# A change to a kernel

A Trainium2 kernel in Tile for eight cores. Each change is traced through the code before it is run; then its result is given, and at the end why.

## The inputs

From the reference program:

~~~python
D_MODEL = 1024
BATCH = 1
SEQ = 256
DEPTH = 2
MIX_A = 512
SGU_GROUPS = 4
SGU_DG = MIX_A // SGU_GROUPS
CHUNK = 128
N_Q_HEADS = 8
N_KV_HEADS = 2
HEAD_DIM = 64
GQ = N_Q_HEADS // N_KV_HEADS
MIX_B = N_Q_HEADS * HEAD_DIM
MIX_WIDTH = MIX_A + MIX_B
WINDOW = 128
BLOCK = 128
N_BUCKETS = 32
MAX_DISTANCE = 128
D_FF = 2816
IN_COLS = 2 * MIX_A + MIX_B + 2 * N_KV_HEADS * HEAD_DIM
EPS = 1e-6
NEG_INF = -1e30
kernel_name = "hybrid_sgu_swa_macaron_encoder"
_drawn_inputs = setup_float32
def setup_float32(seed: int = 0) -> dict:
    key = jax.random.key(0)
    ks = jax.random.split(key, 20)
    f = jnp.float32
    nrm = lambda k, shape, scale: jax.random.normal(k, shape, f) * scale
    gain = lambda k, shape: 1.0 + 0.05 * jax.random.normal(k, shape, f)
    return {
        "x": jax.random.normal(ks[0], (BATCH, SEQ, D_MODEL), f),
        "ffn1_norm": gain(ks[1], (DEPTH, D_MODEL)),
        "ffn1_w_in": nrm(ks[2], (DEPTH, D_MODEL, 2 * D_FF), D_MODEL ** -0.5),
        "ffn1_w_out": nrm(ks[3], (DEPTH, D_FF, D_MODEL), D_FF ** -0.5),
        "mix_norm": gain(ks[4], (DEPTH, D_MODEL)),
        "w_mix_in": nrm(ks[5], (DEPTH, D_MODEL, IN_COLS), D_MODEL ** -0.5),
        "sgu_norm": gain(ks[6], (DEPTH, MIX_A)),
        "sgu_w": nrm(ks[7], (DEPTH, SGU_GROUPS, CHUNK, CHUNK), 0.5 * CHUNK ** -0.5),
        "sgu_b": gain(ks[8], (DEPTH, SGU_GROUPS, CHUNK)),
        "q_norm": gain(ks[9], (DEPTH, HEAD_DIM)),
        "k_norm": gain(ks[10], (DEPTH, HEAD_DIM)),
        "sink": nrm(ks[11], (DEPTH, N_Q_HEADS), 0.5),
        "rel_bias": nrm(ks[12], (N_BUCKETS, N_Q_HEADS), 0.5),
        "w_mix_out": nrm(ks[13], (DEPTH, MIX_WIDTH, D_MODEL), MIX_WIDTH ** -0.5),
        "ffn2_norm": gain(ks[14], (DEPTH, D_MODEL)),
        "ffn2_w_in": nrm(ks[15], (DEPTH, D_MODEL, 2 * D_FF), D_MODEL ** -0.5),
        "ffn2_w_out": nrm(ks[16], (DEPTH, D_FF, D_MODEL), D_FF ** -0.5),
    }
def setup_float32(seed=0):
    import zlib
    import numpy as np
    out = dict(_drawn_inputs(seed))
    spreads = {}
    factors = {'sgu_norm': 3.929, 'q_norm': 8.0, 'k_norm': 8.0, 'sink': 8.0}
    for name, (base, spread) in spreads.items():
        noise = np.random.default_rng([zlib.crc32(name.encode()), seed]).standard_normal(out[name].shape)
        drawn = base * np.exp(spread * noise) if base else spread * noise
        out[name] = __import__('jax').numpy.asarray(drawn.astype(out[name].dtype))
    for name, factor in factors.items():
        out[name] = (out[name] * factor).astype(out[name].dtype)
    return out
def setup_inputs():
    return {k: jnp.asarray(v).astype(jnp.bfloat16) for k, v in setup_float32(0).items()}
~~~

## The kernel

This version passes the check below. Parts that the changes do not touch are left out, as marked.

~~~python
import math
import ml_dtypes
import numpy as np
from concourse import mybir
import concourse.bass as bass
BF = mybir.dt.bfloat16
HF = mybir.dt.float16
F32 = mybir.dt.float32
A = mybir.AluOpType
AF = mybir.ActivationFunctionType
AX = mybir.AxisListType
ET = mybir.EngineType
G8 = [list(range(8))]
ALL = ("core_a", "core_b", "hbm")
D = 1024
EPS = 1e-6
GC = math.sqrt(2.0 / math.pi)
EHI = float(ml_dtypes.bfloat16(EPS / D))
ELO = float(ml_dtypes.bfloat16(EPS / D - EHI))
# ... lines 20 to 26 stand in the diff
        "sgu_norm": (None, ALL),
        "sgu_w": (None, ("core_a", "core_b"), None, None),
        "sgu_b": (None, ("core_a", "core_b"), None),
        "sink": (None, ALL),
        "rel_bias": (None, ALL),
    }
def _bucket(rel):
# ... lines 34 to 48 left out
def kernel(tc, ins, outs):
    nc = tc.nc
    PE, V, S, P = nc.tensor, nc.vector, nc.scalar, nc.gpsimd
    x, out = ins["x"], outs[0]
    const_d = nc.inline_tensor(_consts(), name="k_consts")
    vskew = nc.dram_tensor("vskew", [128, 512], BF, kind="Internal")
    with (
        tc.sbuf_pool(name="wp", bufs=1) as wp,
        tc.sbuf_pool(name="rp", bufs=1) as rp,
        tc.sbuf_pool(name="sb", bufs=1) as sb,
        tc.sbuf_pool(name="sb2", bufs=2) as sb2,
# ... lines 60 to 72 stand in the diff
        idhalf = wp.tile([128, 128], HF, name="idhalf")
        identf = wp.tile([128, 128], F32, name="identf")
        ident2 = wp.tile([128, 128], F32, name="ident2")
        ones = wp.tile([128, 128], BF, name="ones")
        onesh = wp.tile([128, 64], HF, name="onesh")
        blk = wp.tile([128, 128], BF, name="blk")
        ehi = wp.tile([8, 128], BF, name="ehi")
        elo = wp.tile([8, 128], BF, name="elo")
        eps1 = wp.tile([128, 1], F32, name="eps1")
        eps2 = wp.tile([128, 1], F32, name="eps2")
        xa = [wp.tile([128, 1024], BF, name=f"xa{h}") for h in range(2)]
# ... lines 84 to 96 stand in the diff
        gqr = wp.tile([2, 64], BF, name="gqr")
        gkr = wp.tile([2, 64], BF, name="gkr")
        gqk2 = wp.tile([2, 2, 64], F32, name="gqk2")
        gqkc = wp.tile([128, 2], F32, name="gqkc")
        gs = wp.tile([128, 2, 64], BF, name="gs")
        snk = wp.tile([128, 2], BF, name="snk")
        relc = wp.tile([33, 1], BF, name="relc")
        bias = [[wp.tile([128, 258], BF, name=f"bias{l}{h}") for h in range(2)] for l in range(2)]
        vb16 = wp.tile([128, 512], BF, name="vb16")
        wz = vb16
        zz = [wp.tile([128, 256], HF, name=f"zz{h}") for h in range(2)]
        mk = wp.tile([1, 1], F32, name="mk")
        wq = []
        def pbank(shape, dt, name, tag):
            n = 2048 // (4 if dt == F32 else 2)
            t = ps.tile([128, n], dt, name=name, tag=tag)
            v = t[0 : shape[0], 0 : math.prod(shape[1:])]
            return v if len(shape) == 2 else v.rearrange("p (a b) -> p a b", b=shape[2])
        def dep(a, b):
# ... lines 116 to 152 stand in the diff
            ld_mix(0)
            for f, l in ((2, 0), (1, 1)):
                ld_in(f, l)
                ld_out(f, l)
            ld_mix(1)
            ld_in(2, 1)
            ld_out(2, 1)
            S.dma_start(out=xa[0][:], in_=x[0, 0:128, :])
            S.dma_start(out=grow[0:8, :], in_=ins["ffn1_norm"][0, :].rearrange("(s p) -> s p", p=128))
# ... lines 162 to 172 stand in the diff
            P.dma_start(out=relc[0:32, :], in_=ins["rel_bias"][:, :])
            P.dma_start(out=grow[9:11, :], in_=ins["mix_norm"][:, :])
            P.dma_start(out=grow[11:13, :], in_=ins["ffn2_norm"][:, :])
            P.dma_start(out=gqr[:], in_=ins["q_norm"][:, :])
            P.dma_start(out=gkr[:], in_=ins["k_norm"][:, :])
            V.memset(wz[:], 0.0)
# ... lines 179 to 192 left out
            P.tensor_scalar(out=ident2[:], in0=identf[:], scalar1=2.0, scalar2=None, op0=A.mult)
            V.tensor_scalar(out=idhalf[:], in0=identf[:], scalar1=0.5, scalar2=None, op0=A.mult)
            with tc.collective(replica_groups=G8, shared_outs=shared, sems=len(shared)) as cc:
                sem_i = [0]
                def xchg(dst, src, **kw):
                    s = cc.sems[sem_i[0]]
                    sem_i[0] += 1
                    inc = cc.remote_dma_broadcast_einops(dst, src, remote_sem=s, **kw)
                    cc.wait_inc(s, inc, acquire=[dst])
                def a2a(dst, src):
                    xchg(dst[:], src[:], rearrange="R p S f -> S p R f")
                def mark():
                    return P.memset(mk[:], 0.0)
                def ag(dst, src, pat="R p f -> S p R f"):
                    xchg(dst[:], src[:], repeat=pat)
                xin, rows, ss0 = [None, None], [None, None], [None, None]
                xold, xg = [None, None], [None, None]
                xin0 = [wp.tile([128, 8, 128], HF, name=f"xin0{h}") for h in range(2)]
                def init_half(h):
                    pts = [pbank([128, 4, 128], BF, name=f"pt{h}{c}", tag=(("o0", "o1"), ("t", "g"))[h][c]) for c in range(2)]
                    if h == 0:
                        pgc = pbank([128, 8], BF, name="pgc", tag="st")
                        PE.transpose(pgc[:], grow[0:8, :], ident[0:8, 0:8])
                        V.tensor_copy(gcol[:, 0:8], pgc[:])
                    for r in range(8):
                        PE.transpose(pts[r // 4][:, r % 4, :], xa[h][:, 128 * r : 128 * r + 128], ident[:])
                    sq = sb.tile([128, 1024], BF, name="sq0", tag="po0")
                    ss0[h] = sb.tile([128, 1], F32, name="ss0", tag=f"ss0{h}")
                    S.activation(sq[:], xa[h][:], AF.Square, accum_out=ss0[h][:])
                    if h:
                        for r in range(4, 8):
                            S.activation(xin0[h][:, r, :], pts[1][:, r - 4, :], AF.Copy, scale=gcol[:, r : r + 1])
                    for c in range(2 - h):
                        V.tensor_tensor(out=xin0[h][:, 4 * c : 4 * c + 4, :], in0=pts[c][:], in1=gcol[:, 4 * c : 4 * c + 4].unsqueeze(2).to_broadcast([128, 4, 128]), op=A.mult)
                    xin[h] = xin0[h]
                pend = [[], []]
                def warm(tag, n, c=512):
                    t = pbank([128, 512], F32, name="warm", tag=tag)
                    for _ in range(n):
                        PE.matmul(t[:, 0:c], ident[:], wz[:, 0:c], start=True, stop=True)
                NEXT = {9: 11, 11: 8, 8: 10, 10: 12}
                def flush(h, n=9):
                    for _ in range(n):
                        if pend[h]:
                            pend[h].pop(0)()
                def bc_mm(h, o):
                    if rows[h] is None:
                        PE.matmul(o, ss0[h][:].to_broadcast([128, 128]), identf[:], start=True, stop=True)
                    else:
                        PE.matmul(o, ones[0:8, :], rows[h][:], start=True, stop=True)
                def rstd1(src, name, scale, eps):
                    t = sb.tile([128, src.shape[-1]], F32, name="ln" + name, tag="ln" + name)
                    S.activation(t[:], src, AF.Ln, scale=scale, bias=eps[:])
                    return t
                def rstd2(o, t):
                    S.activation(o, t[:], AF.Exp, scale=-0.5)
                def rstd(o, src, name, scale, eps):
                    rstd2(o, rstd1(src, name, scale, eps))
                def ffn_norm(h):
                    pbc = pbank([128, 128], F32, name="pbc", tag="st")
                    bc_mm(h, pbc[:])
                    ibc = sb2.tile([128, 128], HF, name="ibc", tag=f"ibc{h}")
# ... lines 255 to 282 stand in the diff
                            ibc = ffn_norm(h)
# ... lines 284 to 298 stand in the diff
                    uu = sb.tile([128, 3, 128], HF, name="uu", tag="uu")
                    hh = sb2.tile([128, 3, 128], HF, name="hh", tag="hh")
                    rn = (128, 128, 96)
                    pgs = (pg[:, 0, :], pg[:, 1, :], pg2[:])
                    pus = (pu[:, 0, :], pu1[:] if send else pu[:, 1, :], pu2[:])
                    def at(t, i):
                        return t[0 : rn[i], i, :]
                    def e(i):
                        S.activation(at(ee, i), at(gg, i), AF.Exp, scale=-1.0)
                    def n(i):
                        S.activation(at(ee, i), at(ee, i), AF.Ln, bias=1.0)
                    def g(i):
                        S.activation(at(sl, i), at(ee, i), AF.Exp, scale=-1.0)
                    def u(i):
                        V.tensor_tensor(out=at(uu, i), in0=pus[i], in1=ibc[0 : rn[i], :], op=A.mult)
                    def w(i):
                        V.tensor_tensor(out=at(sl, i), in0=at(sl, i), in1=at(gg, i), op=A.mult)
                    def o(i):
                        V.tensor_tensor(out=at(hh, i), in0=at(sl, i), in1=at(uu, i), op=A.mult)
                        if send:
                            send(i, at(hh, i))
                    for i in range(3):
                        V.tensor_tensor(out=at(gg, i), in0=pgs[i], in1=ibc[0 : rn[i], :], op=A.mult)
                    for fn, i in ((e, 0), (e, 1), (n, 0), (e, 2), (g, 0), (n, 1), (n, 2), (g, 1), (g, 2)):
                        fn(i)
                    for fn, i in ((w, 0), (u, 0), (u, 1), (o, 0), (w, 1), (mid, 3), (o, 1), (mid, 2), (u, 2), (w, 2), (o, 2)):
# ... lines 325 to 330 stand in the diff
                    o1 = pbank([128, 4, 128], F32, name="o1", tag="o1")
                    for k in range(3):
                        n = (128, 128, 96)[k]
                        for d in range(8):
                            o = (o0, o1)[d // 4]
                            PE.matmul(o[:, d % 4, :], w[0:n, k, 128 * d : 128 * d + 128], hh[0:n, k, :], start=(k == 0 and d % 4 == 0), stop=(k == 2 and d % 4 == 3))
                        if k == 1:
                            mid()
                    po = sb.tile([128, 8, 128], HF, name="po", tag=f"po{h}")
# ... lines 340 to 353 stand in the diff
                    return sq
                def stats(h, st, sq, gi):
                    xn = xold[h]
                    prow = pbank([1, 128], F32, name="prow", tag="st")
                    PE.matmul(prow[:], ones[:, 0:1], sq[:], start=True, stop=True)
                    row = sb.tile([1, 128], BF, name="row", tag=f"row{h}")
# ... lines 360 to 366 stand in the diff
                        ng = NEXT[gi]
                        xg[h] = sb2.tile([128, 128], F32, name="xgn", tag=f"xg{h}")
                        P.tensor_scalar(out=xg[h][:], in0=xn[:], scalar1=gcol[:, ng : ng + 1], scalar2=None, op0=A.mult)
                    xin[h], rows[h] = rg[st][h], rs[st][h]
                def reduce_to_next(h, st, gi):
                    box = []
                    def part1():
                        red = pbank([128, 128], F32, name="red", tag="red")
                        for s in range(8):
                            PE.matmul(red[:], idhalf[:], ra[st][h][:, s, :], start=(s == 0), stop=(s == 7))
                        box.append(red)
                    return [part1, lambda: finish_half(h, st, box[0], gi), lambda: box.append(next_x(h, box[0])), lambda: stats(h, st, box[1], gi)]
# ... lines 379 to 381 left out
                def do_ffn(f, l, st, gi, extra=()):
                    for h in range(2):
                        flush(h)
                        hhs[h] = ffn_in(h, f, l, lambda n: flush(1 - h, 1) if len(pend[1 - h]) == n else None)
                        if extra:
                            extra.pop(0)()
                        ffn_out(h, f, l, st, lambda: flush(1 - h))
# ... lines 389 to 397 stand in the diff
                        flush(h)
                        if bcs[h] is None:
                            bcs[h] = ffn_norm(h) if h else None
                        ffn_in(h, f, l, ibc=bcs[h], send=lambda i, t, h=h: xchg(rh[i][h][:], t, repeat="R p f -> S p R f"))
                        if h == 0:
                            bcs[1] = ffn_norm(1)
                        fin[h] = pbank([128, 128], F32, name="fin", tag=("o0", "o1")[h])
                        PE.matmul(fin[h][:], xold[h][:], ident2[:], start=True, stop=False)
                    for h in range(2):
                        red = fin[h]
                        for k in range(3):
                            for r in range(8):
                                PE.matmul(red[:], rh[k][h][:, r, :], w[0 : (128, 128, 96)[k], k, r, :], start=False, stop=(k == 2 and r == 7))
                        xs = sb.tile([128, 128], BF, name="xsf", tag=f"xsf{h}")
                        ev = V.tensor_scalar(out=xs[:], in0=red[:], scalar1=0.5, scalar2=None, op0=A.mult)
                        ag(rg[st][h], xs)
                    for h in range(2):
                        i = nc.sync.dma_start(out=out[0, 128 * h : 128 * h + 128, :], in_=rg[st][h][:].rearrange("p a b -> p (a b)"))
                        if h == 0:
                            dep(i, ev)
                def do_mix(l, st, gi):
                    pqk, pz, pzu, pss, sm, sqk, qkT, vbt, iv, ibc, pexp, den, psc, red = ([None] * 2 for _ in range(14))
                    tt, sg, yy, rv = ([None] * 2 for _ in range(4))
# ... lines 421 to 423 left out
                    def head_mm(h, i):
                        if i:
                            bc_mm(h, sm[h][:, 0:128])
                        else:
                            PE.matmul(sm[h][:, 128:129], rows[h][:], ones[0:8, 0:1], start=True, stop=True)
# ... lines 429 to 432 left out
                    def head_ex(h, i):
                        if i:
                            ibc[h] = sb.tile([128, 128], HF, name="ibcm", tag=f"ibc{h}")
# ... lines 436 to 439 left out
                    def pqk_mm(h):
                        pqk[h] = pbank([128, 128], F32, name="pqk", tag=("g", "u")[h])
                        pz[h] = pbank([128, 192], F32, name="pz", tag=("u2", "t")[h])
                        pzu[h] = pbank([64, 128], F32, name="pzu", tag=("t", "u2")[h])
                        sm[h] = pbank([128, 132], F32, name="sm", tag=("o0", "o1")[h])
                        pss[h] = pbank([128, 128], F32, name="pss", tag=("o1", "o0")[h])
                        for r in range(8):
                            PE.matmul(pqk[h][:, 0:128], wm[l][:, r, 0:128], xin[h][:, r, :], start=(r == 0), stop=(r == 7))
                        sqk[h] = sb.tile([128, 128], BF, name="sqk", tag=f"sqk{h}")
                        S.activation(sqk[h][:], pqk[h][:, 0:128], AF.Square)
                    def pss_mm(h, i):
                        q = pss[h]
                        if i:
                            PE.matmul(q[:], blk[:], sqk[h][:], start=False, stop=True)
                        else:
                            PE.matmul(q[:], ehi[:], rows[h][:], start=True, stop=False)
                            PE.matmul(q[:], elo[:], rows[h][:], start=False, stop=False)
                    def pz_mm(h, c):
                        for r in range(4 * c, 4 * c + 4):
                            PE.matmul(pz[h][:, 0:192], xin[h][:, r, :], wm[l][:, r, 192:384], start=(r == 0), stop=(r == 7))
# ... lines 460 to 500 left out
                    def ssv(h):
                        y = yy[h]
                        ssvs[h] = sb.tile([128, 1], F32, name="ssv", tag=f"ssv{h}")
                        junk = sb.tile([128, 128], BF, name="junk", tag="junk")
                        V.scalar_tensor_tensor(out=junk[:], in0=y[:, 0:128], scalar=1.0, in1=y[:, 0:128], op0=A.mult, op1=A.mult, accum_out=ssvs[h][:])
# ... lines 506 to 508 left out
                    def vn(h):
                        vns[h] = sb.tile([128, 64], HF, name="vn", tag=f"vn{h}")
                        V.scalar_tensor_tensor(out=vns[h][:], in0=yy[h][:, 0:64], scalar=rv[h][:], in1=gs[:, l, :], op0=A.mult, op1=A.mult)
                    psgs = [None] * 2
                    def gate_b(h):
                        psg = psgs[h] = pbank([64, 128], F32, name="psg", tag="st")
                        PE.matmul(psg[:], ones[0:1, 0:64], brow[:, l, :], start=True, stop=False)
                    def gate_w(h):
                        PE.matmul(psgs[h][:], vns[h][:], wsT[l][:], start=False, stop=True)
                    def gate2(h):
                        cs = sb.tile([64, 128], HF, name="cs", tag=f"cs{h}")
                        V.tensor_tensor(out=cs[:], in0=psgs[h][:], in1=yy[h][0:64, 128:256], op=A.mult)
                        ag(rcs[st][h], cs)
                    def att_b(h):
                        psc[h] = pbank([128, 257], F32, name="psc", tag=("red", "g")[h])
                        PE.matmul(psc[h][:], ident[:], bias[l][h][:, 0:257], start=True, stop=False)
                    def scores(h, bs):
                        for b in bs:
                            PE.matmul(psc[h][:, 128 * b : 128 * b + 128], qkT[h][:, 0, :], qkT[b][:, 1, :], start=False, stop=(b == 1))
                    def att_m(h):
                        nm = nms[h] = sb.tile([128, 1], F32, name="nm", tag=f"nm{h}")
                        V.tensor_reduce(out=nm[:], in_=psc[h][:], axis=AX.X, op=A.min)
                    def att_e(h):
                        nm = nms[h]
                        pexp[h] = sb.tile([128, 257], HF, name="pexp", tag=f"pexp{h}")
                        den[h] = sb.tile([128, 1], F32, name="den", tag=f"den{h}")
                        S.activation(pexp[h][:], psc[h][:], AF.Exp, bias=nm[:], scale=-1.0, accum_out=den[h][:])
                    rdens = [None, None]
                    rb, pdg, ppT, pT, pao = [None] * 2, [None] * 2, [None] * 2, [None] * 2, [None] * 2
                    def att_x(h):
                        ppT[h] = pbank([128, 2, 128], HF, name="ppT", tag=("t", "u")[h])
                        for b in range(2):
                            PE.transpose(ppT[h][:, b, :], pexp[h][:, 128 * b : 128 * b + 128], identh[:])
                    def att_t(h):
                        pT[h] = sb.tile([128, 2, 128], HF, name="pT", tag=f"pT{h}")
# ... lines 544 to 547 left out
                    def att_d(h):
                        rden = rdens[h]
                        pdg[h] = sb.tile([128, 128], HF, name="pdg", tag=f"pdg{h}")
                        V.tensor_scalar(out=pdg[h][:], in0=identh[:], scalar1=rden[:], scalar2=None, op0=A.mult)
                    def att_b2(h):
                        pr = pbank([64, 128], F32, name="pr", tag=("red", "g")[h])
                        PE.matmul(pr[:], onesh[:], pdg[h][:], start=True, stop=True)
                        rb[h] = sb.tile([64, 128], HF, name="rb", tag=f"rb{h}")
                        S.activation(rb[h][:], pr[:], AF.Copy)
                    def att_p(h):
                        pao[h] = pbank([64, 128], F32, name="pao", tag=("o0", "o1")[h])
                        for b in range(2):
                            PE.matmul(pao[h][:], vbt[b][:], pT[h][:, b, :], start=(b == 0), stop=(b == 1))
                    def att_o(h):
                        ca = sb.tile([64, 128], HF, name="ca", tag=f"ca{h}")
# ... lines 563 to 568 stand in the diff
                        else:
                            first = False
                        src = (rcs, rca)[i][st][h]
                        for r in range(8):
                            PE.matmul(red[h][:], wmo[l][:, i, r, :], src[:, r, :], start=(first and r == 0), stop=(not first and r == 7))
# ... lines 574 to 579 stand in the diff
                    head_mm(0, 0)
                    head_ln(0, 0)
                    pss_mm(0, 0)
                    pss_mm(0, 1)
                    nrm(0)
                    head_mm(0, 1)
# ... lines 586 to 589 left out
                    flush(1, 3)
# ... lines 591 to 594 left out
                    flush(1)
# ... lines 596 to 603 left out
                    warm("st", 1)
# ... lines 605 to 609 left out
                    warm("st", 1)
# ... lines 611 to 635 left out
                    warm("o0", 1)
                    att_x(0)
                    warm("o0", 1)
# ... lines 639 to 648 left out
                    warm("o1", 3)
# ... lines 650 to 673 left out
                    pend[0] = tail(0)
                    flush(0, 2)
# ... lines 676 to 680 left out
                    flush(0)
                    warm("u2", 2)
                    pend[1] = [lambda: mout(1, 0)] + tail(1)
                    late.append(1)
                pset = []
                def setup_res():
                    for i in range(2):
                        V.scalar_tensor_tensor(out=gqk2[:, i, :], in0=gqr[:], scalar=-0.125, in1=gkr[:], op0=A.mult, op1=A.mult)
                    init_half(1)
                    pv = pbank([128, 512], F32, name="pv", tag="st")
                    PE.matmul(pv[:], relc[:].to_broadcast([33, 128]), cst[:], start=True, stop=True)
                    S.activation(vb16[:], pv[:], AF.Copy, scale=-1.0)
                    P.dma_start(out=vskew[:, :], in_=vb16[:])
                    def rest():
                        px = pbank([128, 528], BF, name="px", tag="red")
                        for h in range(2):
                            PE.transpose(px[:, 128 * h : 128 * h + 128], xo[h][:], ident[:])
                        PE.transpose(px[:, 512:525], grow[:], ident[0:13, 0:13])
                        for l in range(2):
                            PE.transpose(px[:, 256 + 128 * l : 384 + 128 * l], wsn[:, l, :], ident[:])
                        pq = pbank([128, 2], F32, name="pq", tag="u2")
                        PE.transpose(pq[:], gqk2[:].rearrange("l a b -> l (a b)"), identf[0:2, 0:2])
                        for h in range(2):
# ... lines 704 to 709 stand in the diff
                        for h in range(2):
                            xg[h] = sb2.tile([128, 128], F32, name=f"xg{h}", tag=f"xg{h}")
                            P.tensor_scalar(out=xg[h][:], in0=xold[h][:], scalar1=gcol[:, 9:10], scalar2=None, op0=A.mult)
                        for l in range(2):
                            for h in range(2):
                                P.tensor_scalar(out=bias[l][h][:, 256:257], in0=snk[:, l : l + 1], scalar1=-1.0, scalar2=None, op0=A.mult)
                        for h in range(2):
                            P.dma_start(out=bias[0][h][:, 0:256], in_=bass.AP(vskew, 255 - 128 * h, [[511, 128], [1, 256]]))
                    pset.append(rest)
                def setup_mix():
                    pset[0]()
                warm("red", 4)
                init_half(0)
# ... lines 723 to 735 stand in the diff
~~~

## The check

Each version is built for the chip and then run in the instruction-level simulator with its race detector on. The run must end, and the outputs must be finite and agree with the reference within bounds. A version can fail by a data race, a semaphore race, a deadlock, NaN or inf, wrong values, a read of memory that it has not written, or a refusal by the build. The simulator fills memory that was never written with NaN and refuses most reads of bytes that still belong to an earlier tile. Tile gives a tile its slot at its first write; tiles of one tag take their slots in the order in which the code first writes them, while other ready work may be reordered; a deadlock over slots is found when the kernel is built. The race detector takes semaphore waits and drains, with what follows from them, as order. Queue order serves between TensorE's matmuls and transposes, except in the row-tile case below; on another engine it does not order a compute instruction's write after an earlier compute instruction's read, whatever the distance. It also counts as data races, when nothing orders them, two engines on one PSUM bank and 32-partition quadrant, reads included; two matmuls from different row tiles of one tiling mode into one bank and quadrant; and two Pool instructions in which different Q7 cores both read or both write the same 16 partitions, the cores being counted from each operand's start partition. A wait on an engine's compute instruction covers its earlier compute instructions. Most reads of SBUF or PSUM bytes last written under another tensor's name are refused, padding included.

## Change 1, to the kernel above

~~~diff
--- before.py
+++ after.py
@@ -20,7 +20,7 @@
 FF = ((1, 0), (2, 0), (1, 1), (2, 1))
 def input_shard_spec():
     return {
-        "ffn1_w_out": (None, ALL, None),
+        "ffn1_w_out": (None, None, ALL),
         "w_mix_out": (None, None, ALL),
         "mix_norm": (None, ALL),
         "ffn2_norm": (None, ALL),
@@ -60,13 +60,14 @@
         tc.psum_pool(name="ps", bufs=1) as ps,
     ):
         pid = nc.sync.partition_id()
-        ra = {s: [rp.tile([128, 8, 128], HF, name=f"ra{s}{h}") for h in range(2)] for s in (0, 2, 3)}
+        ra = {s: [rp.tile([128, 8, 128], HF, name=f"ra{s}{h}") for h in range(2)] for s in (2,)}
         rcs = {s: [rp.tile([64, 8, 128], HF, name=f"rcs{s}{h}") for h in range(2)] for s in (1, 4)}
         rca = {s: [rp.tile([64, 8, 128], HF, name=f"rca{s}{h}") for h in range(2)] for s in (1, 4)}
-        rh = [[rp.tile([(128, 128, 96)[k], 8, 128], HF, name=f"rh{k}{h}") for h in range(2)] for k in range(3)]
+        rhs = {s: [[rp.tile([(128, 128, 96)[k], 8, 128], HF, name=f"rh{s}{k}{h}") for h in range(2)] for k in range(3)] for s in (0, 3, 5)}
+        rh = rhs[5]
         rg = [[rp.tile([128, 8, 128], HF if s < 5 else BF, name=f"rg{s}{h}") for h in range(2)] for s in range(6)]
         rs = [[rp.tile([8, 128], BF, name=f"rs{s}{h}") for h in range(2)] for s in range(5)]
-        shared = [t[:] for grp in (*ra.values(), *rcs.values(), *rca.values(), *rh, *rg, *rs) for t in grp]
+        shared = [t[:] for grp in (*ra.values(), *rcs.values(), *rca.values(), *rhs[0], *rhs[3], *rhs[5], *rg, *rs) for t in grp]
         cst = wp.tile([33, 512], BF, name="cst")
         ident = wp.tile([128, 128], BF, name="ident")
         identh = wp.tile([128, 128], HF, name="identh")
@@ -84,13 +85,14 @@
         xo = [wp.tile([128, 128], BF, name=f"xo{h}") for h in range(2)]
         grow = wp.tile([13, 128], BF, name="grow")
         gcol = wp.tile([128, 13], F32, name="gcol")
+        gcolh = wp.tile([128, 13], F32, name="gcolh")
         wg, wu, wo = {}, {}, {}
         for f, l in FF:
-            wg[f, l] = wp.tile([128, 8, 352], BF, name=f"wg{f}{l}")
-            wu[f, l] = wp.tile([128, 8, 352], BF, name=f"wu{f}{l}")
-            wo[f, l] = wp.tile([128, 3, 1024] if (f, l) != (2, 1) else [128, 3, 8, 128], BF, name=f"wo{f}{l}")
-        wm = [wp.tile([128, 8, 384], BF, name=f"wm{l}") for l in range(2)]
-        wmo = [wp.tile([64, 2, 8, 128], BF, name=f"wmo{l}") for l in range(2)]
+            wg[f, l] = wp.tile([128, 8, 352], BF, name=f"wg{f}{l}") if (f, l) != (2, 1) else wg[1, 0]
+            wu[f, l] = wp.tile([128, 8, 352], BF, name=f"wu{f}{l}") if (f, l) != (2, 1) else wu[1, 0]
+            wo[f, l] = wp.tile({(2, 0): [128, 3, 1024], (2, 1): [128, 3, 8, 128]}.get((f, l), [128, 8, 3, 128]), BF, name=f"wo{f}{l}")
+        wm = [wp.tile([128, 8, 384], BF, name="wm")] * 2
+        wmo = [wp.tile([64, 2, 8, 128], BF, name="wmo")] * 2
         wsn = wp.tile([128, 2, 128], BF, name="wsn")
         wsT = [wp.tile([128, 128], BF, name=f"wsT{l}") for l in range(2)]
         brow = wp.tile([1, 2, 128], BF, name="brow")
@@ -116,37 +118,49 @@
             tc.add_manual_dep(a.ins, b.ins.name, mybir.DependencyInfo(mybir.DependencyClass.Sync, mybir.DependencyReason.DATA), reason="pace")
         def release(us, inst=None):
             while wq and us >= wq[0][0] - 0.05:
-                c, fn = wq.pop(0)
+                c, fn, _ = wq.pop(0)
                 us -= c
                 i = fn()
                 if inst is not None:
                     dep(i, inst)
+        def need(tag, inst):
+            while any(e[2] == tag for e in wq):
+                release(wq[0][0], inst())
         def ld_in(f, l):
             w = ins[f"ffn{f}_w_in"][l, :, :]
             def one(t, o, c):
                 return 1.08, lambda: nc.sync.dma_start(out=t[f, l][:, 4 * c : 4 * c + 4, :], in_=w[512 * c : 512 * c + 512, bass.ds(pid * 352 + o, 352)].rearrange("(r p) c -> p r c", p=128))
-            wq.extend([one(wg, 0, 0), one(wg, 0, 1), one(wu, 2816, 0), one(wu, 2816, 1)])
+            wq.extend([(*one(wg, 0, 0), ("in", f, l)), (*one(wg, 0, 1), ("in", f, l)), (*one(wu, 2816, 0), ("in", f, l)), (*one(wu, 2816, 1), ("in", f, l))])
         def ld_out(f, l):
             w = ins[f"ffn{f}_w_out"][l, :, :]
             t = wo[f, l]
+            if f == 1:
+                s = w.rearrange("(r q) d -> r q d", q=352)
+                for c in range(2):
+                    v = s[4 * c : 4 * c + 4, 0:256, :].rearrange("r (p t) d -> p r t d", t=2)
+                    wq.append((0.79, lambda v=v, c=c: nc.sync.dma_start(out=t[:, 4 * c : 4 * c + 4, 0:2, :], in_=v), ("out", f, l)))
+                for c in range(2):
+                    v = s[4 * c : 4 * c + 4, 256:352, :].rearrange("r p d -> p r d")
+                    wq.append((0.55, lambda v=v, c=c: nc.sync.dma_start(out=t[0:96, 4 * c : 4 * c + 4, 2, :], in_=v), ("out", f, l)))
+                return
             for k in range(3):
                 n = (128, 128, 96)[k]
                 if (f, l) == (2, 1):
                     s = w[:, bass.ds(pid * 128, 128)].rearrange("(r q) d -> r q d", q=352)[:, 128 * k : 128 * k + n, :].rearrange("r p d -> p r d")
                     for c in range(2):
-                        wq.append((0.73, lambda s=s, n=n, k=k, c=c: nc.sync.dma_start(out=t[0:n, k, 4 * c : 4 * c + 4, :], in_=s[:, 4 * c : 4 * c + 4, :])))
+                        wq.append((0.73, lambda s=s, n=n, k=k, c=c: nc.sync.dma_start(out=t[0:n, k, 4 * c : 4 * c + 4, :], in_=s[:, 4 * c : 4 * c + 4, :]), ("out", f, l)))
                 else:
-                    s = w[128 * k : 128 * k + n, :] if f == 1 else w[bass.ds(pid * 352 + 128 * k, n), :]
-                    wq.append((0.75, lambda s=s, n=n, k=k: nc.sync.dma_start(out=t[0:n, k, :], in_=s)))
+                    s = w[bass.ds(pid * 352 + 128 * k, n), :]
+                    wq.append((0.75, lambda s=s, n=n, k=k: nc.sync.dma_start(out=t[0:n, k, :], in_=s), ("out", f, l)))
         def ld_mix(l):
             w = ins["w_mix_in"][l, :, :]
             offs = [1024 + 64 * pid, 1536 + 64 * (pid // 4), 64 * pid, 512 + 64 * pid, 576 + 64 * pid - 128 * (pid % 2), 1664 + 64 * (pid // 4)]
             def one(i, o):
                 return 0.73, lambda: nc.sync.dma_start(out=wm[l][:, :, 64 * i : 64 * i + 64], in_=w[:, bass.ds(o, 64)].rearrange("(r p) c -> p r c", p=128))
-            wq.extend(one(i, o) for i, o in enumerate(offs))
+            wq.extend((*one(i, o), ("mix", l)) for i, o in enumerate(offs))
             v = ins["w_mix_out"][l, :, :]
             for i in range(2):
-                wq.append((0.73, lambda i=i: nc.sync.dma_start(out=wmo[l][:, i, :, :], in_=v[512 * i : 512 * i + 512, :].rearrange("(r p) d -> p r d", p=64))))
+                wq.append((0.73, lambda i=i: nc.sync.dma_start(out=wmo[l][:, i, :, :], in_=v[512 * i : 512 * i + 512, :].rearrange("(r p) d -> p r d", p=64)), ("mixo", l)))
         with tc.manual_schedule(engines={ET.PE, ET.DVE, ET.Activation, ET.Pool, ET.SP}):
             ld_in(1, 0)
             ld_out(1, 0)
@@ -162,11 +176,11 @@
             S.preload_act_table_set("natural_log_exp_and_others")
             release(4.4)
             nc.sync.dma_start(out=xa[1][:], in_=x[0, 128:256, :])
-            release(2.3)
             for h in range(2):
                 nc.sync.dma_start(out=xo[h][:], in_=x[0, 128 * h : 128 * h + 128, bass.ds(pid * 128, 128)])
             nc.sync.dma_start(out=grow[8:9, :], in_=ins["ffn1_norm"][1:2, bass.ds(pid * 128, 128)])
             nc.sync.dma_start(out=wsn[:], in_=ins["sgu_w"][:, 0, :, :].rearrange("l p q -> p l q"))
+            release(1.6)
             P.memset(identf[:], 0.0)
             P.affine_select(out=identf[:], in_=identf[:], compare_op=A.not_equal, fill=1.0, base=0, pattern=[[-1, 128]], channel_multiplier=1)
             P.dma_start(out=cst[:], in_=const_d[:, :])
@@ -255,28 +269,34 @@
                     rstd(ibc[:], pbc[:], "bc", 1.0 / D, eps1)
                     return ibc
                 def ffn_in(h, f, l, mid=lambda n: None, ibc=None, send=None):
+                    need(("in", f, l), mark)
                     xi, g_w, u_w = xin[h], wg[f, l], wu[f, l]
-                    cols = [(0, 128), (128, 256), (256, 352)]
                     pg = pbank([128, 2, 128], F32, name="pg", tag="g")
                     pg2 = pbank([96, 128], F32, name="pg2", tag="t")
                     pu = pbank([128, 2, 128], F32, name="pu", tag="u")
                     pu1 = pbank([128, 128], F32, name="pu1", tag="red") if send else None
                     pu2 = pbank([96, 128], F32, name="pu2", tag="u2")
-                    def mm(o, w, c):
+                    def lhs(w, r, k):
+                        if k == 2:
+                            return w[:, r, 256:352]
+                        if f == 1:
+                            return w[:, r, 0:256].rearrange("p (a t) -> p a t", t=2)[:, :, k]
+                        return w[:, r, 128 * k : 128 * k + 128]
+                    def mm(o, w, k):
                         for r in range(8):
-                            PE.matmul(o, w[:, r, c[0] : c[1]], xi[:, r, :], start=(r == 0), stop=(r == 7))
+                            PE.matmul(o, lhs(w, r, k), xi[:, r, :], start=(r == 0), stop=(r == 7))
                     if not started:
                         started.append(1)
-                        for w, o2, o1 in ((g_w, pg, pg2), (u_w, pu, pu2)):
+                        for w, os in ((g_w, (pg[:, 0, :], pg[:, 1, :], pg2[:])), (u_w, (pu[:, 0, :], pu1[:], pu2[:]))):
+                            same = w is g_w
                             for c in range(2):
                                 for k in range(3):
                                     for r in range(4 * c, 4 * c + 4):
-                                        o = o2[:, k, :] if k < 2 else o1[:]
-                                        PE.matmul(o, w[:, r, cols[k][0] : cols[k][1]], xi[:, r, :], start=(r == 0 and k != 1), stop=(r == 7 and k != 0))
+                                        PE.matmul(os[k], lhs(w, r, k), xi[:, r, :], start=(r == 0 and not (same and k == 1)), stop=(r == 7 and not (same and k == 0)))
                                 if ibc is None:
                                     ibc = ffn_norm(h)
                     else:
-                        mm(pg[:, 0, :], g_w, cols[0])
+                        mm(pg[:, 0, :], g_w, 0)
                         if late:
                             flush(1 - h, 1)
                         if ibc is None:
@@ -284,15 +304,15 @@
                         if late:
                             late.pop()
                             flush(1 - h, 2)
-                        mm(pg[:, 1, :], g_w, cols[1])
-                        mm(pg2[:], g_w, cols[2])
+                        mm(pg[:, 1, :], g_w, 1)
+                        mm(pg2[:], g_w, 2)
                         if len(pend[1 - h]) == 1:
                             flush(1 - h)
-                        mm(pu[:, 0, :], u_w, cols[0])
-                        mm(pu1[:] if send else pu[:, 1, :], u_w, cols[1])
+                        mm(pu[:, 0, :], u_w, 0)
+                        mm(pu1[:] if send else pu[:, 1, :], u_w, 1)
                         if len(pend[1 - h]) == 4:
                             flush(1 - h, 1)
-                        mm(pu2[:], u_w, cols[2])
+                        mm(pu2[:], u_w, 2)
                     gg = sb2.tile([128, 3, 128], HF, name="gg", tag="gg")
                     ee = sb.tile([128, 3, 128], F32, name="ee", tag="ee")
                     sl = sb2.tile([128, 3, 128], HF, name="sl", tag="sl")
@@ -325,6 +345,7 @@
                         fn(i)
                     return hh
                 def ffn_out(h, f, l, st, mid):
+                    need(("out", f, l), mark)
                     hh = hhs[h]
                     w = wo[f, l]
                     o0 = pbank([128, 4, 128], F32, name="o0", tag="o0")
@@ -340,14 +361,17 @@
                     V.tensor_copy(po[:, 0:4, :], o0[:])
                     S.activation(po[:, 4:8, :], o1[:], AF.Copy)
                     a2a(ra[st][h], po)
-                    release(2.0 if h and st in (0, 3) else 3.3, mark())
-                def finish_half(h, st, red, gi):
+                    release(2.9, mark())
+                def finish_half(h, st, red, gi, half=False):
                     xs = sb.tile([128, 128], HF, name="xs", tag=f"xs{h}")
-                    V.scalar_tensor_tensor(out=xs[:], in0=red[:], scalar=gcol[:, gi : gi + 1], in1=xg[h][:], op0=A.mult, op1=A.add)
+                    V.scalar_tensor_tensor(out=xs[:], in0=red[:], scalar=(gcolh if half else gcol)[:, gi : gi + 1], in1=xg[h][:], op0=A.mult, op1=A.add)
                     ag(rg[st][h], xs)
-                def next_x(h, red):
+                def next_x(h, red, half=False):
                     xn = sb2.tile([128, 128], F32, name="xn", tag=f"xold{h}")
-                    V.tensor_tensor(out=xn[:], in0=red[:], in1=xold[h][:], op=A.add)
+                    if half:
+                        V.scalar_tensor_tensor(out=xn[:], in0=red[:], scalar=0.5, in1=xold[h][:], op0=A.mult, op1=A.add)
+                    else:
+                        V.tensor_tensor(out=xn[:], in0=red[:], in1=xold[h][:], op=A.add)
                     sq = sb.tile([128, 128], BF, name="sq", tag=f"sq{h}")
                     S.activation(sq[:], xn[:], AF.Square)
                     xold[h] = xn
@@ -360,7 +384,7 @@
                     S.activation(row[:], prow[:], AF.Copy)
                     ag(rs[st][h], row, "R p f -> S (R p) f")
                     if h == 1 and st in (0, 1, 3, 4):
-                        release(4.8 if st in (0, 3) else 3.8, mark())
+                        release(6.6 if st in (0, 3) else 3.8, mark())
                     if h == 0 and st in (1, 4):
                         release(1.1, mark())
                     if gi != 12:
@@ -389,9 +413,45 @@
                         if extra:
                             extra.pop(0)()
                         pend[h] = reduce_to_next(h, st, gi)
+                def do_ffn_ag(f, l, st, gi, extra=(), pace=()):
+                    w = wo[f, l]
+                    rr = rhs[st]
+                    extra, pace = list(extra), list(pace)
+                    for h in range(2):
+                        flush(h)
+                        ffn_in(
+                            h,
+                            f,
+                            l,
+                            lambda n: flush(1 - h, 1) if len(pend[1 - h]) == n else None,
+                            send=lambda i, t: xchg(rr[i][h][:], t, repeat="R p f -> S p R f"),
+                        )
+                        if h == 0 and pace:
+                            release(pace.pop(0), mark())
+                        if extra:
+                            extra.pop(0)()
+                    need(("out", f, l), mark)
+                    for h in range(2):
+                        red = pbank([128, 128], F32, name="redf", tag=("o0", "o1")[h])
+                        for k in range(3):
+                            n = (128, 128, 96)[k]
+                            for r in range(8):
+                                PE.matmul(red[:], w[0:n, r, k, :], rr[k][h][:, r, :], start=(k == 0 and r == 0), stop=(k == 2 and r == 7))
+                            if h == 1 and k == 0:
+                                stats(0, st, sq0, gi)
+                                if pace:
+                                    release(pace.pop(0), mark())
+                        finish_half(h, st, red, gi, True)
+                        if h == 0:
+                            sq0 = next_x(h, red, True)
+                        else:
+                            sq1 = next_x(h, red, True)
+                            stats(1, st, sq1, gi)
                 def do_last():
                     f, l, st = 2, 1, 5
                     w = wo[f, l]
+                    need(("in", 2, 1), mark)
+                    need(("out", 2, 1), mark)
                     fin = [None, None]
                     bcs = [None, None]
                     for h in range(2):
@@ -563,6 +623,7 @@
                         V.tensor_tensor(out=ca[:], in0=pao[h][:], in1=rb[h][:], op=A.mult)
                         ag(rca[st][h], ca)
                     def mout(h, i):
+                        need(("mixo", l), mark)
                         if red[h] is None:
                             red[h] = pbank([128, 128], F32, name="redm", tag=("red", "o1")[h])
                             first = True
@@ -574,6 +635,7 @@
                     def tail(h):
                         box = []
                         return [lambda: finish_half(h, st, red[h], gi), lambda: box.append(next_x(h, red[h])), lambda: stats(h, st, box[0], gi)]
+                    need(("mix", l), mark)
                     flush(0)
                     pqk_mm(0)
                     pz_mm(0, 0)
@@ -704,6 +766,7 @@
                             xold[h] = sb2.tile([128, 128], F32, name=f"xold{h}", tag=f"xold{h}")
                             V.tensor_copy(xold[h][:], px[:, 128 * h : 128 * h + 128])
                         V.tensor_copy(gcol[:, 8:13], px[:, 520:525])
+                        V.tensor_scalar(out=gcolh[:, 8:13], in0=px[:, 520:525], scalar1=0.5, scalar2=None, op0=A.mult)
                         V.tensor_copy(gqkc[:], pq[:])
                         for l in range(2):
                             V.tensor_copy(wsT[l][:], px[:, 256 + 128 * l : 384 + 128 * l])
@@ -723,13 +786,12 @@
                 P.dma_start(out=brow[:], in_=ins["sgu_b"][:, 0, :].unsqueeze(0))
                 P.dma_start(out=snk[:], in_=ins["sink"].rearrange("l o -> o l").partition_broadcast(128).rearrange("p o l -> p (o l)"))
                 warm("red", 1)
-                release(2.25)
                 nc.sync.dma_start(out=gs[:], in_=ins["sgu_norm"][:, :].partition_broadcast(128))
-                do_ffn(1, 0, 0, 9, extra=[setup_res, setup_mix])
+                do_ffn_ag(1, 0, 0, 9, extra=[setup_res, setup_mix], pace=[1.9, 0.75])
                 do_mix(0, 1, 11)
                 for h in range(2):
                     P.tensor_copy(bias[1][h][:, 0:256], bias[0][h][:, 0:256])
                 do_ffn(2, 0, 2, 8)
-                do_ffn(1, 1, 3, 10)
+                do_ffn_ag(1, 1, 3, 10, pace=[1.1, 0.75])
                 do_mix(1, 4, 12)
                 do_last()
~~~

### Trace

1. Hunks, in order.
 - `ffn1_w_out` is sharded on its last axis.
 - `ra` keeps only stage 2. `rhs` has stages 0, 3 and 5, and `shared` follows.
 - `gcolh` is new. `wg`/`wu` of (2,1) alias (1,0), `wm` and `wmo` become one tile each, and ffn1's `wo` is [128,8,3,128].
 - `wq` entries gain a tag, and `need` and a new `ld_out` path appear. `release(2.3)` becomes `release(1.6)` and is moved below the `wsn` load.
 - `ffn_in` uses `lhs(w, r, k)`, and its first pass uses `pu1` (tag "red").
 - `ffn_out`, `finish_half`, `next_x` and `stats` get new paces and a half option.
 - `do_ffn_ag` is new (tags "o0", "o1"). `do_last`, `mout` and `do_mix` call `need`. `rest` writes `gcolh`, and the calls change.

2. Shard and layout. Each core now holds [2, 2816, 128] of `ffn1_w_out`, so `s` is [8,352,128]. `"r (p t) d -> p r t d"` with t=2 puts rows 352r+2p and 352r+2p+1 in partition p, slots k=0 and 1. The destination `t[:, 4c:4c+4, 0:2, :]` is [128,4,2,128], the same shape. `lhs` for f==1 takes columns 2a+k, so output partition a of chunk k is hidden unit 2a+k. After the gather, `rr[k][h][p, r, :]` is core r's unit 2p+k, which meets `w[p, r, k, :]`. For k=2, units 256+p meet rows 256+p, with n=96 on both sides. The contraction is therefore right. A stationary step of 2 elements stays inside one partition, as the Trainium skill requires of every dimension after the first.

3. The half factor. `idhalf` no longer serves ffn1. `finish_half` computes red·(0.5g)+xg through `gcolh`, and `next_x` computes 0.5·red+xold. Each has one PSUM input. `gcolh[:, 8:13]` is written in `rest`. Indices 9 and 10 are read, and `setup_mix` runs after `ffn_in(1)` but before the first `finish_half`. Columns 0 to 7 are never read.

4. Semaphores. `shared` holds ra 2, rcs 4, rca 4, rhs 18, rg 12 and rs 10, which is 50. Calls to `xchg`: each `do_ffn_ag` makes 6+2+2=10, two make 20; two mixes make 16; `do_ffn` makes 6; `do_last` makes 6+2=8. The total is 50, one semaphore per call, and each receive buffer is filled once. No peer overwrites a buffer still being read.

5. Space per partition. `ra` falls by 8 KiB and `rhs` adds 24 KiB. The aliases save 11264 bytes, `wm` 6144 and `wmo` 4096. That is about +16.4 KiB against −21 KiB, so the total shrinks.

6. Are the shared weight tiles overwritten too early in code order? The budgets, by hand:
 - `release(4.4)` takes in(1,0), and `release(1.6)` takes two of out(1,0).
 - Pace 1.9 takes .55+.55+.73, one of mix(0). Pace .75 takes a second.
 - `stats(1, 0)` with 6.6 takes the remaining six (4.38) and two of in(2,0).
 - In `do_mix(0)`, `stats(0,1)` takes the third of in(2,0). `need` at `ffn_in` takes the fourth.
 - `stats(1,1)` with 3.8 takes out(2,0) and one of in(1,1). The first 2.9 takes two more. The second takes the fourth and two of out(1,1).
 - Pace 1.1 takes the last two of out(1,1). Pace .75 takes the first of mix(1).

 By then `mout(1, 0)` of layer 0 has been flushed inside `do_ffn(2,0)`, so every printed read of `wm`/`wmo` for layer 0 is earlier in the code. `stats(1,3)` takes seven of mix(1) and one of in(2,1). That one writes `wg[1,0]`, long after its reads. `stats(0,4)` takes a second, and `need` in `do_last` issues the rest before their first read. Tile tracks each overwrite as a write after reads of the same tile.

7. `need` itself. Each turn passes `wq[0][0]`, so exactly one entry is popped, and the loop ends because tags are consumed in order. `mark()` sits on Pool after earlier work only, and the DMA waits for it. Nothing before the mark needs that DMA.

8. First pass of `ffn_in`. For the gate, bank "g" is cleared by k=0, r=0. k=1 starts with start False and overwrites columns whose bits are clear, as the Trainium skill's PSUM page states. For u, k=0 is in bank "u" and k=1 in "red", each with its own start and stop. `send` is set on this call, so `pu1` exists.

9. Can tag "red" deadlock? In `do_ffn_ag(1,1)`, h=0, `pend[1]` holds four entries from `do_ffn(2,0)`, and `late` is empty. So `mm(pu1...)` writes "red", then `flush(1 - h, 1)` runs `part1`, whose `red` needs the same slot before `u(1)` has been written in the code. PE must stall until DVE has run `u(1)`. What stands before `u(1)` on DVE is three `gg` products, `w(0)` and `u(0)`. These need pg, pg2, `pu[:,0]` and ibc, all issued on PE before `part1`, plus ScalarE's Exp/Ln chain on `gg`. None needs `pu2`, which PE issues after `part1`. The first reader of `red` is `finish_half` at `(mid, 3)`, after `u(1)`. So the wait is one-way: `u(1)` frees the slot, `part1` runs, then `pu2`. It costs time but forms no cycle if only per-engine order is kept.

10. The rest of that pass: `(mid,3)` runs `finish_half`, `(mid,2)` runs `next_x`, and `flush(1)` at h=1 runs `stats`, so `xin[1]` and `rows[1]` are set before `ffn_in(1)`. For h=1, `pend[0]` is empty.

11. Banks in `do_ffn_ag`. `redf` uses "o0" and "o1". Inside h=1, `stats(0)` uses "st". DVE reads "o0" while PE fills "o1", which are different banks. `sq0` is bound at h=0 before its use, and `xg[0]` is rewritten only after `finish_half(0)` read it. Entering `do_mix(0)`, both pend lists are empty, so its flushes do nothing. `sm` and `pss` follow the last readers of o0 and o1. The omitted lines of `do_mix` are not judged.

12. Source lifetimes. `hh` chunks are sent as in `do_last`, and later writes to `hh` touch other columns. `hh` has two buffers, whose reuse Tile orders behind the send.

13. Weighing. Arithmetic, counts, space and aliasing all close. The riskiest new access is `part1` taking bank "red" between the write of `pu1` and its reader. It closes because `u(1)` precedes every DVE instruction that needs `part1` or `pu2`. The residual risk is a slot deadlock at build. The forecast is a pass.

Verdict before the run: it passes the check (chance of passing: 77 in 100).

### Result

The version passed the check.

## Why change 1 passed

A near version read memory that it had not written, or went out of bounds:

~~~text
concourse.bass_interp.WorkerFailure: Worker process crashed during simulation: 1 (exit code 1), 3 (exit code 1), 5 (exit code 1), 8 (exit code 1)
Worker 1 raised RuntimeError: Attempt to read data for sbuf tensor wm_191 (id: 86) accessed memory that's uninitialized
(The other workers' errors are in this exception's `raised`, and on stderr.)
~~~

From that version to this one (the hunks that bear on the fault; 7 others are left out):

~~~diff
--- before.py
+++ after.py
@@ -119,14 +119,17 @@
         def release(us, inst=None):
             while wq and us >= wq[0][0] - 0.05:
-                c, fn = wq.pop(0)
+                c, fn, _ = wq.pop(0)
                 us -= c
                 i = fn()
                 if inst is not None:
                     dep(i, inst)
+        def need(tag, inst):
+            while any(e[2] == tag for e in wq):
+                release(wq[0][0], inst())
         def ld_in(f, l):
             w = ins[f"ffn{f}_w_in"][l, :, :]
             def one(t, o, c):
                 return 1.08, lambda: nc.sync.dma_start(out=t[f, l][:, 4 * c : 4 * c + 4, :], in_=w[512 * c : 512 * c + 512, bass.ds(pid * 352 + o, 352)].rearrange("(r p) c -> p r c", p=128))
-            wq.extend([one(wg, 0, 0), one(wg, 0, 1), one(wu, 2816, 0), one(wu, 2816, 1)])
+            wq.extend([(*one(wg, 0, 0), ("in", f, l)), (*one(wg, 0, 1), ("in", f, l)), (*one(wu, 2816, 0), ("in", f, l)), (*one(wu, 2816, 1), ("in", f, l))])
         def ld_out(f, l):
             w = ins[f"ffn{f}_w_out"][l, :, :]
@@ -155,8 +158,8 @@
             def one(i, o):
                 return 0.73, lambda: nc.sync.dma_start(out=wm[l][:, :, 64 * i : 64 * i + 64], in_=w[:, bass.ds(o, 64)].rearrange("(r p) c -> p r c", p=128))
-            wq.extend(one(i, o) for i, o in enumerate(offs))
+            wq.extend((*one(i, o), ("mix", l)) for i, o in enumerate(offs))
             v = ins["w_mix_out"][l, :, :]
             for i in range(2):
-                wq.append((0.73, lambda i=i: nc.sync.dma_start(out=wmo[l][:, i, :, :], in_=v[512 * i : 512 * i + 512, :].rearrange("(r p) d -> p r d", p=64))))
+                wq.append((0.73, lambda i=i: nc.sync.dma_start(out=wmo[l][:, i, :, :], in_=v[512 * i : 512 * i + 512, :].rearrange("(r p) d -> p r d", p=64)), ("mixo", l)))
         with tc.manual_schedule(engines={ET.PE, ET.DVE, ET.Activation, ET.Pool, ET.SP}):
             ld_in(1, 0)
@@ -441,9 +447,10 @@
                         else:
                             sq1 = next_x(h, red, True)
-                            pend[1] = [lambda: stats(1, st, sq1, gi)]
+                            stats(1, st, sq1, gi)
                 def do_last():
                     f, l, st = 2, 1, 5
                     w = wo[f, l]
-                    release(99, mark())
+                    need(("in", 2, 1), mark)
+                    need(("out", 2, 1), mark)
                     fin = [None, None]
                     bcs = [None, None]
@@ -628,4 +636,5 @@
                         box = []
                         return [lambda: finish_half(h, st, red[h], gi), lambda: box.append(next_x(h, red[h])), lambda: stats(h, st, box[0], gi)]
+                    need(("mix", l), mark)
                     flush(0)
                     pqk_mm(0)
~~~

The riskiest place is the first use of the single `wm` tile in `do_mix(0)`. `wm` has no writer except the queued loads, and a load runs only when `release` pops it.

Before `do_mix(0)`, this version's paces 1.9 and .75 pop one mix load each, so 64-column chunks 0 and 1 are in. `pqk_mm(0)` reads columns 0:128, which those two cover. `pz_mm(0, 0)` then reads 192:384, chunks 3 to 5.

In this version `stats(1, st, sq1, gi)` is called at once. Its release of 6.6 pops the other six mix loads (4.38) before `do_mix(0)`, and `need(("mix", l), mark)` would pop any `wm` load left.

The near version put that call in `pend[1] = [lambda: stats(1, st, sq1, gi)]`, so the `release` inside it waited for `flush(1,3)`, which stands after `pz_mm(0, 0)`, and no `need` forced the loads out earlier. The near version's paces are not printed, so which chunks were missing is not shown. The message, "accessed memory that's uninitialized" on `wm_191`, fits. The reading instruction is not named, and `pz_mm(0, 0)` is the likely one.

The deciding rule, that a matmul may not read never-written SBUF, comes from the message and the code. That a load is issued only when `release` pops it comes from the code.

On a chip. No chip run of this version is shown, and a pass in the simulator leaves that open.

The trace in hindsight. The forecast was right. Step 6 decided it: its recounted budgets put all eight layer-0 mix loads before `do_mix(0)`. Step 13 ranked the "red" bank as the main risk; the near run shows that load timing broke first, and no line of `need` or the direct `stats` call was named as the guard of the first `wm` reads.

Step 5 is false in "about +16.4 KiB": 24 KiB minus 8 KiB plus 52 bytes for `gcolh` is 16436 bytes, 16.05 KiB. The total still shrinks, as 21504 bytes are saved.

The 50 semaphores in step 4 recount correctly. The result settles the build-deadlock doubt of steps 9 and 13. Step 11 is too wide in "its flushes do nothing": that holds for the flushes before `pend[0] = tail(0)`, but after it `flush(0, 2)` and the later `flush(0)` run the tail, whose `stats(0, 1)` step 6 counts. Step 11 left the omitted `do_mix` lines unjudged, and step 12 took the ordering behind the send on trust.

To carry over. When weight loads are popped from a paced queue and a change defers or moves a call that pops it, recount which loads have been issued before each reader, column slice by column slice, and look for a forced drain in front of that reader.
